# A change to a kernel

A Trainium2 kernel in raw Bass. Each change is traced through the code before it is run; then its result is given, and at the end why.

## The inputs

From the reference program:

~~~python
D_MODEL = 1024
BATCH = 1
SEQ = 256
DEPTH = 2
HEAD_DIM = 64
QBLOCK = 128
ROPE_THETA = 10000.0
PLE_DIM = 256
LN_EPS = 1e-5
RMS_EPS = 1e-6
NEG = -1e30
BIG = 1e30
A_HEADS = 8
IDX_HEADS = 8
IDX_DIM = 64
DSA_TOPK_MAX = 256
B_HEADS = 8
CMP_LEN = 32
CMP_STRIDE = 16
SEL_LEN = 32
SEL_BLOCKS_MAX = 8
WINDOW = 512
C_HEADS = 16
FORGET_BIAS_INIT = 3.0
N_EXPERTS = 64
TOP_K = 8
N_GROUPS = 8
TOPK_GROUPS = 4
D_EXPERT = 256
ROUTED_SCALE = 2.5
EXPERT_BLOCK = 256
N_EVEN = (DEPTH + 1) // 2
N_ODD = DEPTH // 2
ALPHA = (2.0 * DEPTH) ** 0.25
BETA = (8.0 * DEPTH) ** -0.25
MIX_A = A_HEADS * HEAD_DIM
MIX_B = B_HEADS * HEAD_DIM
MIX_EVEN = MIX_A + MIX_B
MIX_ODD = C_HEADS * HEAD_DIM
EVEN_SPLITS = (MIX_A, HEAD_DIM, HEAD_DIM, IDX_HEADS * IDX_DIM, IDX_DIM, IDX_HEADS, MIX_B, 6 * HEAD_DIM, 3 * B_HEADS)
EVEN_COLS = sum(EVEN_SPLITS)
ODD_SPLITS = (MIX_ODD, MIX_ODD, MIX_ODD, C_HEADS)
ODD_COLS = sum(ODD_SPLITS)
kernel_name = 'hybrid_dsa_nsa_fox_moe_trunk'
~~~

The reference program's inputs, by name, type and shape:

~~~text
x: float32 [1, 256, 1024]
p: float32 [2, 1, 256, 256]
ev_w_in: float32 [1, 1024, 2144]
ev_b_gate: float32 [1, 24]
ev_cmp_pos_k: float32 [1, 32, 64]
ev_cmp_w1_k: float32 [1, 2048, 64]
ev_cmp_w2_k: float32 [1, 64, 64]
ev_cmp_pos_v: float32 [1, 32, 64]
ev_cmp_w1_v: float32 [1, 2048, 64]
ev_cmp_w2_v: float32 [1, 64, 64]
ev_w_o: float32 [1, 1024, 1024]
od_w_in: float32 [1, 1024, 3088]
od_b_f: float32 [1, 16]
od_w_o: float32 [1, 1024, 1024]
ln1_g: float32 [2, 1024]
ln1_b: float32 [2, 1024]
ln2_g: float32 [2, 1024]
ln2_b: float32 [2, 1024]
router_w: float32 [2, 1024, 64]
router_bias: float32 [2, 64]
exp_w1: float32 [2, 64, 1024, 256]
exp_w3: float32 [2, 64, 1024, 256]
exp_w2: float32 [2, 64, 256, 1024]
sh_w1: float32 [2, 1024, 256]
sh_w3: float32 [2, 1024, 256]
sh_w2: float32 [2, 256, 1024]
ple_w_gate: float32 [2, 1024, 1024]
ple_w_proj: float32 [2, 256, 1024]
ple_norm_g: float32 [2, 1024]
~~~

## The kernel

This version passes the check below. Parts that the changes do not touch are left out, as marked.

~~~python
from contextlib import ExitStack
import numpy as np
import concourse.bass as bass
from concourse import mybir
ALU = mybir.AluOpType
ACT = mybir.ActivationFunctionType
F32 = mybir.dt.float32
AX_X = mybir.AxisListType.X
P = 128
D = 1024
DC = D // P
SEQ = 256
NT = SEQ // P
# ... lines 14 to 23 left out
FOX_HEADS = 16
# ... lines 25 to 28 left out
N_CMP = (SEQ - CMP_LEN) // CMP_STRIDE + 1
CMP_PAD = 16
NE = 64
TOP_E = 8
N_GROUPS = 8
TOP_GROUPS = 4
FE = 256
ROUTED_SCALE = 2.5
QA, KA, VA, QI, KI, WI, QB, KC, VC, KS, VS, KW, VW, GB = (
# ... lines 38 to 43 stand in the diff
UNROLL = 4
C_ID = 0
C_CAUSAL = C_ID + P
C_TRI = C_CAUSAL + SEQ
C_COS = C_TRI + 2 * SEQ
C_SIN = C_COS + NT * 32
C_CCOS = C_SIN + NT * 32
C_CSIN = C_CCOS + 32
C_CBIAS = C_CSIN + 32
C_CVALID = C_CBIAS + NT * CMP_PAD
# ... lines 54 to 60 stand in the diff
    t = np.zeros((P, C_END), np.float32)
    r = np.arange(P)
    t[:, C_ID:C_ID + P] = np.eye(P)
    t[:, C_CAUSAL + P:C_CAUSAL + SEQ] = np.where(r[None, :] > r[:, None], NEG, 0.0)
    for c in range(NT):
        tok, pos = c * P + r, np.arange(SEQ)
        t[:, C_TRI + c * SEQ:C_TRI + (c + 1) * SEQ] = tok[:, None] <= pos[None, :]
    inv = 1.0 / (10000.0 ** (np.arange(0, HD, 2, dtype=np.float32) / HD))
    ang = np.arange(SEQ, dtype=np.float32)[:, None] * inv.astype(np.float32)[None, :]
    cos, sin = np.cos(ang), np.sin(ang)
    last = np.arange(N_CMP) * CMP_STRIDE + CMP_LEN - 1
    for c in range(NT):
        t[:, C_COS + 32 * c:C_COS + 32 * c + 32] = cos[c * P:(c + 1) * P]
        t[:, C_SIN + 32 * c:C_SIN + 32 * c + 32] = sin[c * P:(c + 1) * P]
        ok = np.zeros((P, CMP_PAD), bool)
        ok[:, :N_CMP] = last[None, :] <= (c * P + r)[:, None]
        t[:, C_CBIAS + CMP_PAD * c:C_CBIAS + CMP_PAD * (c + 1)] = np.where(ok, 0.0, NEG)
        t[:, C_CVALID + CMP_PAD * c:C_CVALID + CMP_PAD * (c + 1)] = ok
    t[:N_CMP, C_CCOS:C_CCOS + 32] = cos[last]
    t[:N_CMP, C_CSIN:C_CSIN + 32] = sin[last]
    for c in range(CMP_PAD):
        t[c, C_REP + c:C_REP + P:CMP_PAD] = 1.0
    for s in range(HEADS):
        t[s * CMP_PAD:(s + 1) * CMP_PAD, C_BD + slot_head(s)] = 1.0
# ... lines 85 to 90 stand in the diff
        def sb(name, *shape):
            return ctx.enter_context(nc.sbuf_tensor(name, [P, *shape], F32))
        sems = {}
        def sem(name):
            if name not in sems:
                sems[name] = ctx.enter_context(nc.semaphore(name))
            return sems[name]
        ps = ctx.enter_context(nc.psum_tensor("ps", [P, 8, 512], F32))
        ring = sb("ring", RING, SLOT)
        const = sb("const", C_END)
        x_tok = sb("x_tok", NT, D)
        xT = sb("xT", DC, SEQ)
        proj = sb("proj", NT, EVEN_COLS)
        qkT = sb("qkT", 17, SEQ)
        roped = sb("roped", NT, 2048)
        pT = sb("pT", 2, 1024)
        o_tok = sb("o_tok", NT, D)
        gb_row = sb("gb_row", 2, D)
        router_w = sb("router_w", DC, NE)
        router_b = sb("router_b", NE)
        p_tok = sb("p_tok", NT, PLE)
        bgate = sb("bgate", 24)
        fox_b = sb("fox_b", FOX_HEADS)
# ... lines 114 to 124 stand in the diff
        small_pT = small[:, 768:1024].rearrange("p (t n) -> p t n", t=NT)
        v_bd = pT[:, 0, 0:512]
        v_fox = proj[:, :, :].rearrange("p t n -> p (t n)")[:, 0:NT * D].rearrange("p (t n) -> p t n", t=NT)
        logf = small[:, 64:64 + NT * FOX_HEADS].rearrange("p (t n) -> p t n", t=NT)
        aug_k = small[:, 256:512]
# ... lines 130 to 138 stand in the diff
        coef_h = rows[:, 32:40]
        mean_var = rows[:, 40:42]
        rstd = rows[:, 42:43]
        ple_ss = rows[:, 43:45]
        best8 = rows[:, 48:56]
        gscore = rows[:, 56:64]
        gmask0 = rows[:, 64:72]
        gmax = rows[:, 72:136].rearrange("p (g e) -> p g e", g=8)
        gate_sig = rows[:, 136:184]
        cmp_m = rows[:, 184:200]
        fox_t = rows[:, 200:232]
        fox_zb = rows[:, 232:264]
        sb_ = rows[:, 264:328]
# ... lines 152 to 158 left out
        ident = const[:, C_ID:C_ID + P]
        block = ctx.enter_context(nc.Block())
        items = []
        def static_item(parts, release):
            items.append((parts, release))
        def piece(w, c0, c1):
            n = c1 - c0
            return ((0, DC * n), (DC, n), w.rearrange("(p c) n -> p c n", c=DC)[:, :, c0:c1])
        proj_pieces = {
            0: [(c, min(c + PIECE, EVEN_COLS)) for c in range(0, EVEN_COLS, PIECE)],
            1: [(3 * D, ODD_COLS)] + [(c, c + PIECE) for c in range(0, 3 * D, PIECE)],
        }
        first_item = {}
        shared_item = {}
        for L in range(DEPTH):
            w_in = a["ev_w_in"][0] if L % 2 == 0 else a["od_w_in"][0]
            w_o = a["ev_w_o"][0] if L % 2 == 0 else a["od_w_o"][0]
            first_item[L] = len(items)
            for n, (c0, c1) in enumerate(proj_pieces[L % 2]):
                static_item([piece(w_in, c0, c1)], ("proj_mm", L, n))
# ... lines 179 to 187 stand in the diff
        def release_value(rel):
            what, L, n = rel
            if what == "proj_mm":
# ... lines 191 to 198 stand in the diff
        for k, (parts, _) in enumerate(items):
# ... lines 200 to 205 stand in the diff
            eng.wait_ge(w_loaded[k % RING], loaded[k])
        UP_N = DC * FE
        DOWN0 = 2 * UP_N
        def ffn_views(slot):
            w1 = ring[:, slot, 0:UP_N].rearrange("p (c f) -> p c f", c=DC)
            w3 = ring[:, slot, UP_N:2 * UP_N].rearrange("p (c f) -> p c f", c=DC)
            w2 = ring[:, slot, DOWN0:DOWN0 + 2 * D].rearrange("p (c n) -> p c n", c=2)
            return w1, w3, w2
        @block.sync
        def _(sp):
            def ffn_load(slot, w1, w3, w2):
                up = "(p c) f -> p (c f)"
# ... lines 218 to 223 stand in the diff
                k = first_item[L]
                e0 = shared_item[L] + 1
                end = e0 + NE + 3
                while k < end:
# ... lines 228 to 237 stand in the diff
                    parts = items[k][0]
                    if parts == "shared":
                        ffn_load(k % RING, a["sh_w1"][L], a["sh_w3"][L], a["sh_w2"][L])
                    elif parts == "expert":
                        e = k - e0
                        ffn_load(k % RING, a["exp_w1"][L, e], a["exp_w3"][L, e], a["exp_w2"][L, e])
                    else:
                        for (lo, hi), (c, n), src in parts:
                            sp.dma_start(slot_view(k, n, c), src).then_inc(w_loaded[k % RING], 16)
                    k += 1
            for t in range(NT):
                sp.wait_ge(sem(f"ple_out{DEPTH - 1}"), t + 1)
                sp.dma_start(out[0, t * P:(t + 1) * P, :], x_tok[:, t, :]).then_inc(sem("out_stored"), 16)
            sp.wait_ge(sem("out_stored"), 16 * NT)
        @block.gpsimd
        def _(pool):
# ... lines 254 to 264 left out
            for L in range(DEPTH):
                if L:
                    pool.wait_ge(sem(f"router_mm{L - 1}"), NT)
                    pool.wait_ge(sem(f"router_dve{L - 1}"), NT)
                    pool.wait_ge(sem(f"pT_tp{L - 1}"), NT)
                pool.dma_start(router_w[:, :, :], a["router_w"][L].rearrange("(p c) n -> p c n", c=DC)).then_inc(sem("layer_loaded"), 16)
# ... lines 271 to 276 stand in the diff
                    pool.dma_start(gb_row[:, 1, :], a[b or g][L].partition_broadcast(P)).then_inc(sem("gb_loaded"), 16)
        UNITS = {0: [("sel", t, g) for t in range(NT) for g in range(2)]
                 + [("win", t, g) for t in range(NT) for g in range(2)]
                 + [("dsa", t, g) for t in range(NT) for g in range(2)],
                 1: [("fox", t, g) for t in range(NT) for g in range(4)]}
        BRANCH = {"sel": (20, 28, VS), "win": (20, 30, VW), "dsa": (0, 8, VA)}
# ... lines 283 to 287 left out
        def _(pe):
# ... lines 289 to 298 left out
            def attention(L):
                units = UNITS[L % 2]
                for u in range(len(units) + 2):
                    if u < len(units):
                        what, t, g = units[u]
# ... lines 304 to 306 left out
                        for s, h in enumerate(unit_slots(g)):
# ... lines 308 to 315 left out
                            else:
                                q0, k0, _ = BRANCH[what]
# ... lines 318 to 320 left out
                    if 1 <= u <= len(units):
                        v = u - 1
                        what, t, g = units[v]
# ... lines 324 to 333 left out
                    if u >= 2:
                        v = u - 2
                        what, t, g = units[v]
# ... lines 337 to 350 left out
            for L in range(DEPTH):
# ... lines 352 to 360 left out
                if L % 2 == 0:
                    for j, (c0, c1) in enumerate(proj_pieces[0]):
# ... lines 363 to 365 left out
                        for t in range(NT):
                            if j >= 2:
                                pe.wait_ge(sem(f"proj_t{t}_{L}"), j - 1)
# ... lines 369 to 372 left out
                    for m in range(4):
                        pe.wait_ge(sem(f"roped{L}"), (1, 3, 4, 5)[m])
# ... lines 375 to 432 left out
                else:
# ... lines 434 to 441 left out
                    for j in range(4):
# ... lines 443 to 445 left out
                        for half in range(2):
                            if j >= 2:
                                pe.wait_ge(sem(f"proj_t{half}_{L}"), j - 1)
# ... lines 449 to 459 left out
                    for j in range(2):
# ... lines 461 to 463 left out
                        for t in range(NT):
                            pe.wait_ge(sem(f"proj_t{t}_{L}"), j + 3)
# ... lines 466 to 480 left out
                for n in range(2):
                    k = shared_item[L] - 2 + n
                    wait_item(pe, k)
                    w = slot_view(k, PIECE, DC)
                    for t in range(NT):
                        for c in range(DC):
                            ins = pe.matmul(ps[:, 4 + 2 * t + n, :], xT[:, c, t * P:(t + 1) * P], w[:, c, :],
                                            start=(c == 0), stop=(c == DC - 1))
                        ins.then_inc(sem(f"wo_mm{L}"), 1)
                transpose_x(3 * L + 1, x_tok, lambda t: pe.wait_ge(sem(f"ln1_out{L}"), t + 1))
                wait_xT(3 * L + 1)
                pe.wait_ge(sem("layer_loaded"), 48 * (L + 1))
                for t in range(NT):
                    for c in range(DC):
                        ins = pe.matmul(ps[:, 4 + t, 0:NE], xT[:, c, t * P:(t + 1) * P], router_w[:, c, :],
# ... lines 496 to 535 stand in the diff
                        ins = pe.transpose(ps[:, 4, c * SEQ + t * P:c * SEQ + (t + 1) * P], p_tok[:, t, c::2], ident)
                    ins.then_inc(sem(f"pT_tp{L}"), 1)
                pe.wait_ge(sem(f"pT_done{L}"), 1)
                wait_item(pe, kp)
                w = slot_view(kp, D, 2)
                for t in range(NT):
                    for half in range(2):
                        for c in range(2):
                            ins = pe.matmul(ps[:, 4 + 2 * t + half, :], ple_pT[:, c, t * P:(t + 1) * P],
                                            w[:, c, half * PIECE:(half + 1) * PIECE], start=(c == 0), stop=(c == 1))
                    ins.then_inc(sem(f"ple_mm{L}"), 1)
                transpose_x(3 * L + 2, x_tok, lambda t: pe.wait_ge(sem(f"ln2_out{L}"), t + 1))
# ... lines 548 to 558 left out
        def _(act):
            def copy_T(name, count):
                for t in range(NT):
                    act.wait_ge(sem("xT_tp"), count + t + 1)
                    act.activation(xT[:, 0:4, t * P:(t + 1) * P],
                                   ps[:, 2 * t, :].rearrange("p (c n) -> p c n", c=4),
                                   ACT.Copy).then_inc(sem(name), 1)
            def attention(L):
                units = UNITS[L % 2]
                for u in range(len(units) + 1):
                    if u < len(units):
                        what, t, g = units[u]
# ... lines 571 to 577 left out
                    if u >= 1:
# ... lines 579 to 584 left out
                        act.activation(pT[:, v % 2, 0:n], ps[:, 4:6, :].rearrange("p b n -> p (b n)")[:, 0:n],
                                       ACT.Copy).then_inc(sem(f"pT_copied{L}"), 1)
            rs_count = [0]
            def rsqrt_guess():
                rs_count[0] += 1
                act.wait_ge(sem("var_ready"), rs_count[0])
                act.activation(rstd, var_eps, ACT.Ln).then_inc(sem("var_ln"), 1)
                act.wait_ge(sem("var_ln"), rs_count[0])
                act.activation(rstd, rstd, ACT.Exp, scale=-0.5).then_inc(sem("rstd_guess"), 1)
            tp = 0
            for L in range(DEPTH):
                copy_T("xT_act", tp)
                tp += NT
                if L % 2 == 0:
# ... lines 599 to 603 left out
                    for need, s, d in dups[0:2]:
                        act.wait_ge(sem(f"roped{L}"), (need + 1 if need == 1 else 3))
                        act.activation(roped[:, :, d * HD:(d + 1) * HD], roped[:, :, s * HD:(s + 1) * HD], ACT.Copy)\
                           .then_inc(sem(f"dup{L}"), 1)
                    for m in range(4):
                        if m == 3:
                            for need, s, d in dups[2:4]:
                                act.wait_ge(sem(f"roped{L}"), 5)
# ... lines 612 to 614 left out
                        act.activation(qkT[:, 4 * m:4 * m + 4, :],
                                       ps[:, 2 * (m % 2):2 * (m % 2) + 2, :].rearrange("p b (c n) -> p (b c) n", c=2),
                                       ACT.Copy).then_inc(sem(f"qkT_copied{L}"), 1)
# ... lines 618 to 626 left out
                    act.activation(small_pT, ps[:, 4, 0:SEQ], ACT.Copy).then_inc(sem("cmp_pT_copied"), 1)
# ... lines 628 to 634 left out
                else:
# ... lines 636 to 645 left out
                    for j in range(2):
                        act.wait_ge(sem(f"proj_mm{L}"), NT + 8 + 2 * j + 1)
                        act.activation(v_fox[:, 0, j * PIECE:(j + 1) * PIECE], ps[:, 2 * j, :], ACT.Copy)\
# ... lines 649 to 651 left out
                tp += NT
                rsqrt_guess()
                rsqrt_guess()
                copy_T("xT_act", tp)
                tp += NT
# ... lines 657 to 675 stand in the diff
                rsqrt_guess()
                for t in range(NT):
                    act.wait_ge(sem(f"ple_mm{L}"), t + 1)
                    act.activation(roped[:, t, 0:D], ps[:, 4 + 2 * t:6 + 2 * t, :], ACT.Square,
# ... lines 680 to 690 left out
        def _(dve):
            step = [0]
            rs_count = [0]
            chain = sem("dve_step")
            def seq(ins):
                step[0] += 1
                ins.then_inc(chain, 1)
                dve.wait_ge(chain, step[0])
# ... lines 699 to 713 left out
            def attention(L):
                units = UNITS[L % 2]
                for u in range(len(units) + 2):
                    if u < len(units):
                        what, t, g = units[u]
# ... lines 719 to 734 left out
                    if u >= 2 and u % 2 == 1:
                        v = u - 2
                        what, t, g = units[v]
# ... lines 738 to 764 left out
            def rsqrt(v, scale, eps):
                rs_count[0] += 1
                dve.tensor_scalar(var_eps, v, scale, eps, ALU.mult, ALU.add).then_inc(sem("var_ready"), 1)
# ... lines 768 to 771 left out
            def layer_norm(L, which, other):
                j = 3 * L + which - 1
                for t in range(NT):
                    for half in range(2):
                        xs = x_tok[:, t, half * PIECE:(half + 1) * PIECE]
                        if which == 1:
                            dve.wait_ge(sem(f"wo_mm{L}"), NT * half + t + 1)
# ... lines 779 to 790 left out
            for L in range(DEPTH):
                copy_T("xT_dve", tp)
                tp += NT
                if L % 2 == 0:
# ... lines 795 to 800 left out
                    for groups in (((QA, 8, 0),), ((KA, 1, 8),), ((QI, 9, 10),), ((QB, 8, 20),), ((KS, 1, 28), (KW, 1, 30))):
                        for src, n, dst in groups:
                            for t in range(NT):
# ... lines 804 to 807 left out
                                if t == NT - 1 and (src, n, dst) == groups[-1]:
                                    ins.then_inc(sem(f"roped{L}"), 1)
                                else:
                                    seq(ins)
                        dve.wait_ge(sem(f"roped{L}"), 1) if groups[0][0] == QA else None
                    dve.wait_ge(sem(f"roped{L}"), 5)
# ... lines 814 to 833 left out
                    dve.tensor_tensor(gate_sig.rearrange("p (t n) -> p t n", t=NT), proj[:, :, GB:GB + 24],
                                      bgate[:, :].unsqueeze(1).to_broadcast([P, NT, 24]), ALU.add).then_inc(sem("gate_z"), 1)
# ... lines 836 to 856 left out
                    for t in range(NT):
                        sc = cmp_s[:, t, :].rearrange("p (s c) -> p s c", s=8)
                        dve.tensor_tensor(sc, sc, const[:, C_CVALID + t * CMP_PAD:C_CVALID + (t + 1) * CMP_PAD]
                                          .unsqueeze(1).to_broadcast([P, 8, CMP_PAD]), ALU.mult).then_inc(sem("cmp_p"), 1)
# ... lines 861 to 864 left out
                    for t in range(NT):
# ... lines 866 to 870 left out
                        dve.tensor_tensor(o_tok[:, t, 512:1024].rearrange("p (h d) -> p h d", h=8),
                                          ps[:, 6 + t, :].rearrange("p (h d) -> p h d", h=8),
                                          coef_h.unsqueeze(2).to_broadcast([P, 8, HD]), ALU.mult).then_inc(sem("cmp_out"), 1)
# ... lines 874 to 896 left out
                else:
# ... lines 898 to 906 left out
                    dve.tensor_tensor(logf.rearrange("p t n -> p (t n)"), z, fox_t, ALU.subtract).then_inc(sem("logf"), 1)
# ... lines 908 to 931 left out
                for t in range(NT):
                    s = sig[:, t, :]
                    dve.wait_ge(sem("router_e"), NT * L + t + 1)
# ... lines 935 to 940 left out
                    seq(dve.tensor_tensor(gscore, gmax[:, :, 0], gmax[:, :, 1], ALU.add))
# ... lines 942 to 944 left out
                    seq(dve.tensor_scalar(gscore, gscore, TAKEN, 1.0, ALU.is_equal, ALU.subtract))
                    gm = gscore.unsqueeze(2).to_broadcast([P, 8, 8])
                    seq(dve.tensor_scalar(gmask0, gscore, 1.0, None, ALU.add))
                    g0 = gmask0.unsqueeze(2).to_broadcast([P, 8, 8])
                    sb3 = sb_.rearrange("p (g e) -> p g e", g=8)
                    seq(dve.tensor_tensor(sb3, sb3, g0, ALU.mult))
                    seq(dve.scalar_tensor_tensor(sb3, gm, -NEG, sb3, ALU.mult, ALU.add))
# ... lines 952 to 993 stand in the diff
                for t in range(NT):
                    dve.wait_ge(sem(f"ple_sq{L}"), t + 1)
                    rsqrt(ple_ss[:, t:t + 1], 1.0 / D, RMS_EPS)
                    dve.wait_ge(sem("gb_loaded"), 32 * (3 * L + 3))
                    seq(dve.scalar_tensor_tensor(y_acc[:, t, :], ps[:, 4 + 2 * t:6 + 2 * t, :].rearrange("p b n -> p (b n)"),
                                                 rstd, gb_row[:, 0, :], ALU.mult, ALU.mult))
                    dve.engine_nop().then_inc(sem("gb_used"), 1)
                for t in range(NT):
                    dve.wait_ge(sem(f"ple_sig{L}"), t + 1)
                    seq(dve.tensor_tensor(y_acc[:, t, :], y_acc[:, t, :], roped[:, t, 0:D], ALU.mult))
                    seq(dve.tensor_tensor(x_tok[:, t, :], x_tok[:, t, :], y_acc[:, t, :], ALU.add))
# ... lines 1005 to 1024 left out
~~~

## The check

Each version is built for the chip and then run in the instruction-level simulator with its race detector on. The run must end, and the outputs must be finite and agree with the reference within bounds. A version can fail by a data race, a semaphore race, a deadlock, NaN or inf, wrong values, a read of memory that it has not written, or a refusal by the build. The simulator fills memory that was never written with NaN and refuses most reads of bytes that still belong to an earlier tile.

## Change 1, to the kernel above

~~~diff
--- before.py
+++ after.py
@@ -38,6 +38,9 @@
     0, 512, 576, 640, 1152, 1216, 1224, 1736, 1800, 1864, 1928, 1992, 2056, 2120)
 EVEN_COLS = 2144
 ODD_COLS = 3 * D + FOX_HEADS
+SLOTS = 64
+PAIRS = NE // 2
+LAG = 4
 RING = 4
 SLOT = 6144
 PIECE = 512
@@ -54,7 +57,8 @@
 C_REP = C_CVALID + NT * CMP_PAD
 C_BD = C_REP + P
 C_DELTA = C_BD + HEADS
-C_END = C_DELTA + FOX_HEADS // 2
+C_IOTA = C_DELTA + FOX_HEADS // 2
+C_END = C_IOTA + SLOTS
 def slot_head(s):
     return 2 * (s % 4) + s // 4
 def constant_table():
@@ -85,6 +89,7 @@
     for h in range(FOX_HEADS):
         t[64 * (h % 2) + h, C_DELTA + h // 2] = 1.0
         t[64 * (h % 2) + 32 + h, C_DELTA + h // 2] = -1.0
+    t[:, C_IOTA:C_IOTA + SLOTS] = np.arange(SLOTS)
     return t
 def build_trunk(nc, a, out):
     with ExitStack() as ctx:
@@ -114,11 +119,13 @@
         small = sb("small", 1024)
         stats = sb("stats", NT, 2, 6)
         selbias = sb("selbias", NT, SEQ)
-        gates = sb("gates", NT, 1 + NE)
+        gates = sb("gates", NT, NE)
+        rows = sb("rows", 512)
+        over_int = ctx.enter_context(nc.sbuf_tensor("over_int", [P, 1], mybir.dt.int32))[:, :]
         scores = roped[:, :, :].rearrange("p t n -> p (t n)").rearrange("p (u n) -> p u n", u=4)
         cmp_w1 = o_tok[:, :, :].rearrange("p t n -> p (t n)").rearrange("p (l f) -> p l f", l=CMP_LEN)
-        h_silu = roped[:, 0, 0:1024].rearrange("p (b n) -> p b n", b=2)
-        h_gated = roped[:, 1, 0:1024].rearrange("p (b n) -> p b n", b=2)
+        h_silu_all = roped[:, 0, 0:512]
+        h_all = roped[:, 0, 512:1024]
         y_acc = o_tok
         cmp_blk = selbias[:, :, :].rearrange("p t n -> p (t n)")[:, 0:CMP_LEN * N_CMP].rearrange("p (l c) -> p l c", l=CMP_LEN)
         cmp_s = small[:, 512:768].rearrange("p (t n) -> p t n", t=NT)
@@ -130,9 +137,21 @@
         proj_flat = proj[:, :, :].rearrange("p t n -> p (t n)")
         aug_q = proj_flat[:, NT * D:NT * D + 8 * SEQ].rearrange("p (h n) -> p h n", h=8)
         aug_d = small[:, 512:768]
+        yT = proj_flat[:, 0:1024].rearrange("p (c n) -> p c n", c=DC)
+        y_pair = proj_flat[:, 1024:2048]
+        xe = proj_flat[:, 2048:3072].rearrange("p (b c n) -> p b c n", b=2, c=DC)
+        sel = proj_flat[:, 3072:3584].rearrange("p (b t n) -> p b t n", b=2, t=NT)
+        selg = proj_flat[:, 3584:3840].rearrange("p (t n) -> p t n", t=NT)
+        selT = roped[:, 0, 1024:1536].rearrange("p (b n) -> p b n", b=2)
+        h_silu = roped[:, 0, 1536:1792].rearrange("p (b n) -> p b n", b=2)
+        h_exp = roped[:, 0, 1792:2048].rearrange("p (b n) -> p b n", b=2)
+        chosen = roped[:, 1, 0:128].rearrange("p (t n) -> p t n", t=NT)
+        place = roped[:, 1, 128:256].rearrange("p (t n) -> p t n", t=NT)
+        gates_over = roped[:, 1, 256:384].rearrange("p (t n) -> p t n", t=NT)
+        over_row = rows[:, 490:491]
+        over_all = rows[:, 491:492]
         ple_pT = pT[:, 0, 0:512].rearrange("p (c n) -> p c n", c=2)
         relu_buf = pT[:, 1, 0:512].rearrange("p (b n) -> p b n", b=2)
-        rows = sb("rows", 512)
         neg_max = rows[:, 0:8].rearrange("p (u s) -> p u s", u=2)
         denom = rows[:, 8:24].rearrange("p (u s) -> p u s", u=2)
         coef = rows[:, 24:32]
@@ -179,9 +198,9 @@
             for n in range(2):
                 static_item([piece(w_o, n * PIECE, (n + 1) * PIECE)], ("wo_mm", L, n))
             shared_item[L] = len(items)
-            items.append(("shared", ("moe_down", L, 0)))
+            items.append(("shared", ("shared_down", L, 0)))
             for e in range(NE):
-                items.append(("expert", ("moe_down", L, e + 1)))
+                items.append(("expert", ("exp_down", L, e)))
             static_item([((0, 2 * D), (2, D), a["ple_w_proj"][L].rearrange("(p c) n -> p c n", c=2))], ("ple_mm", L, 0))
             for n in range(2):
                 static_item([piece(a["ple_w_gate"][L], n * PIECE, (n + 1) * PIECE)], ("ple_mm", L, 1 + n))
@@ -191,8 +210,10 @@
                 return sem(f"proj_mm{L}"), NT * (n + 1)
             if what == "wo_mm":
                 return sem(f"wo_mm{L}"), NT * (n + 1)
-            if what == "moe_down":
-                return sem("moe_down"), L * (NE + 1) + n + 1
+            if what == "shared_down":
+                return sem("shared_down"), L + 1
+            if what == "exp_down":
+                return sem("exp_down"), L * NE + n + 1
             return sem(f"ple_mm{L}"), NT * (n + 1)
         loaded = []
         total = [0] * RING
@@ -200,6 +221,8 @@
             total[k % RING] += 16 * (3 if parts in ("shared", "expert") else len(parts))
             loaded.append(total[k % RING])
         w_loaded = [sem(f"w_loaded{s}") for s in range(RING)]
+        def pair_of(e):
+            return e // 2
         def slot_view(k, n, c):
             return ring[:, k % RING, 0:c * n].rearrange("p (c n) -> p c n", c=c)
         def wait_item(eng, k):
@@ -218,6 +241,12 @@
                 sp.dma_start(ring[:, slot, 0:UP_N], w1.rearrange(up, c=DC)).then_inc(w_loaded[slot], 16)
                 sp.dma_start(ring[:, slot, UP_N:2 * UP_N], w3.rearrange(up, c=DC)).then_inc(w_loaded[slot], 16)
                 sp.dma_start(ring[:, slot, DOWN0:DOWN0 + 2 * D], w2.rearrange(up, c=2)).then_inc(w_loaded[slot], 16)
+            def over_load(L, e):
+                up = "(p c) f -> p (c f)"
+                done = sem(f"over_loaded{L}")
+                sp.dma_start(ring[:, 0, 0:UP_N], a["exp_w1"][L, e].rearrange(up, c=DC)).then_inc(done, 16)
+                sp.dma_start(ring[:, 0, UP_N:2 * UP_N], a["exp_w3"][L, e].rearrange(up, c=DC)).then_inc(done, 16)
+                sp.dma_start(ring[:, 0, DOWN0:DOWN0 + 2 * D], a["exp_w2"][L, e].rearrange(up, c=2)).then_inc(done, 16)
             sp.dma_start(x_tok[:, :, :], a["x"][0].rearrange("(t p) n -> p t n", p=P)).then_inc(sem("x_loaded"), 16)
             sp.dma_start(const[:, :], a["const"]).then_inc(sem("const_loaded"), 16)
             for L in range(DEPTH):
@@ -228,10 +257,19 @@
                     if k == e0 + UNROLL:
                         with sp.Fori(1, NE // UNROLL) as i:
                             for u in range(UNROLL):
-                                sp.wait_ge(sem("moe_down"), i * UNROLL + (L * (NE + 1) + 2 + u - RING))
+                                sp.wait_ge(sem("exp_down"), i * UNROLL + (L * NE + 1 + u - RING))
                                 e = i * UNROLL + u
                                 ffn_load((e0 + u) % RING, a["exp_w1"][L, e], a["exp_w3"][L, e], a["exp_w2"][L, e])
                         k = e0 + NE
+                        sp.wait_ge(sem("over_flag"), L + 1)
+                        flag = sp.value_load(over_int[0:1, 0:1], min_val=0, max_val=1)
+                        with sp.If(flag > 0):
+                            sp.wait_ge(sem("exp_down"), (L + 1) * NE)
+                            over_load(L, 0)
+                            with sp.Fori(1, NE) as e:
+                                sp.wait_ge(sem(f"over_added{L}"), e)
+                                over_load(L, e)
+                            sp.wait_ge(sem(f"over_added{L}"), NE)
                         continue
                     if k >= RING:
                         sp.wait_ge(*release_value(items[k - RING][1]))
@@ -271,6 +309,9 @@
                 pool.dma_start(router_b[:, :], a["router_bias"][L].partition_broadcast(P)).then_inc(sem("layer_loaded"), 16)
                 pool.dma_start(p_tok[:, :, :], a["p"][L, 0].rearrange("(t p) n -> p t n", p=P)).then_inc(sem("layer_loaded"), 16)
                 for n, (g, b) in enumerate((("ln1_g", "ln1_b"), ("ln2_g", "ln2_b"), ("ple_norm_g", None))):
+                    if n == 1:
+                        pool.wait_ge(sem("place_max"), L + 1)
+                        pool.partition_all_reduce(over_all, over_row, P, bass.bass_isa.ReduceOp.max).then_inc(sem("place_all"), 1)
                     if 3 * L + n:
                         pool.wait_ge(sem("gb_used"), NT * (3 * L + n))
                     pool.dma_start(gb_row[:, 0, :], a[g][L].partition_broadcast(P)).then_inc(sem("gb_loaded"), 16)
@@ -496,40 +537,130 @@
                                         start=(c == 0), stop=(c == DC - 1))
                     ins.then_inc(sem(f"router_mm{L}"), 1)
                 pe.wait_ge(sem(f"router_dve{L}"), NT)
-                base = L * (NE + 1)
-                def up(n, par, slot):
+                ks = shared_item[L]
+                def up_all(slot):
                     w1, w3, _ = ffn_views(slot)
                     for b, w in enumerate((w1, w3)):
                         for f in range(2):
                             for c in range(DC):
-                                ins = pe.matmul(ps[:, 4 + 2 * par + b, f * SEQ:(f + 1) * SEQ], w[:, c, f::2],
+                                ins = pe.matmul(ps[:, 4 + b, f * SEQ:(f + 1) * SEQ], w[:, c, f::2],
                                                 xT[:, c, :], start=(c == 0), stop=(c == DC - 1))
-                    ins.then_inc(sem("moe_up"), 1)
-                def down(n, par, slot):
+                    return ins
+                def down_all(slot):
                     _, _, w2 = ffn_views(slot)
-                    pe.wait_ge(sem("moe_h"), n + 1)
-                    if base or not isinstance(n, int) or n >= 1:
-                        pe.wait_ge(sem("moe_added"), n)
                     for t in range(NT):
                         for half in range(2):
                             for f in range(2):
-                                ins = pe.matmul(ps[:, 2 * t + half, :], h_gated[:, par, f * SEQ + t * P:f * SEQ + (t + 1) * P],
+                                ins = pe.matmul(ps[:, 2 * t + half, :], h_all[:, f * SEQ + t * P:f * SEQ + (t + 1) * P],
                                                 w2[:, f, half * PIECE:(half + 1) * PIECE], start=(f == 0), stop=(f == 1))
-                    ins.then_inc(sem("moe_down"), 1)
-                ks = shared_item[L]
+                    return ins
                 wait_item(pe, ks)
-                up(base, 0, ks % RING)
-                with pe.Fori(0, NE // UNROLL) as i:
-                    for u in range(UNROLL):
+                pe.wait_ge(sem("router_e"), NT * (L + 1))
+                up_all(ks % RING).then_inc(sem("shared_up"), 1)
+                pe.wait_ge(sem(f"router_dve{L}"), NT)
+                for t in range(NT):
+                    for c in range(t + 1):
+                        ins = pe.matmul(ps[:, 6 + t, 0:NE], const[:, C_TRI + c * SEQ + t * P:C_TRI + c * SEQ + (t + 1) * P],
+                                        chosen[:, c, :], start=(c == 0), stop=(c == t))
+                ins.then_inc(sem("place_mm"), 1)
+                pe.wait_ge(sem("shared_h"), L + 1)
+                down_all(ks % RING).then_inc(sem("shared_down"), 1)
+                E0, M0 = L * NE, L * PAIRS
+                def gather(e, par, pair_par):
+                    pe.wait_ge(sem("sel_built"), pair_of(e) + (M0 + 1))
+                    pe.wait_ge(sem("xe_copied"), e + E0) if not (L == 0 and isinstance(e, int) and e == 0) else None
+                    for c in range(DC):
+                        for t in range(NT):
+                            ins = pe.matmul(ps[:, 0, c * SLOTS:(c + 1) * SLOTS], x_tok[:, t, c::DC],
+                                            sel[:, pair_par, t, par * SLOTS:(par + 1) * SLOTS], start=(t == 0), stop=(t == NT - 1))
+                    ins.then_inc(sem("gathered"), 1)
+                def exp_up(e, par, slot):
+                    w1, w3, _ = ffn_views(slot)
+                    pe.wait_ge(sem("xe_copied"), e + (E0 + 1))
+                    if not (L == 0 and isinstance(e, int) and e == 0):
+                        pe.wait_ge(sem("exp_h"), e + E0)
+                    for b, w in enumerate((w1, w3)):
+                        for f in range(2):
+                            for c in range(DC):
+                                ins = pe.matmul(ps[:, 1 + b, f * SLOTS:(f + 1) * SLOTS], w[:, c, f::2],
+                                                xe[:, par, c, :], start=(c == 0), stop=(c == DC - 1))
+                    ins.then_inc(sem("exp_up"), 1)
+                def exp_down(e, par, slot, first):
+                    _, _, w2 = ffn_views(slot)
+                    pe.wait_ge(sem("exp_h"), e + (E0 + 1))
+                    if not (L == 0 and first):
+                        pe.wait_ge(sem("y_copied"), e + E0)
+                    if par == 1:
+                        pe.wait_ge(sem("selT_copied"), pair_of(e) + (M0 + 1))
+                    for c in range(DC):
+                        for f in range(2):
+                            ins = pe.matmul(ps[:, 3, c * SLOTS:(c + 1) * SLOTS], w2[:, f, c * P:(c + 1) * P],
+                                            h_exp[:, par, f * SLOTS:(f + 1) * SLOTS], start=(f == 0), stop=(f == 1))
+                    ins.then_inc(sem("exp_down"), 1)
+                def sel_transpose(m):
+                    pe.wait_ge(sem("selg_built"), m + (M0 + 1))
+                    pe.wait_ge(sem("y_copied"), 2 * m + (E0 + 1))
+                    for t in range(NT):
+                        ins = pe.transpose(ps[:, 3, t * P:(t + 1) * P], selg[:, t, :], ident)
+                    ins.then_inc(sem("selT_tp"), 1)
+                def y_transpose(m, first):
+                    pe.wait_ge(sem("y_copied"), 2 * m + (E0 + 2))
+                    if not (L == 0 and first):
+                        pe.wait_ge(sem("yp_copied"), m + M0)
+                    for c in range(DC):
+                        ins = pe.transpose(ps[:, 4 + c // 4, (c % 4) * P:(c % 4 + 1) * P], yT[:, c, :], ident)
+                    ins.then_inc(sem("y_tp"), 1)
+                def scatter(m, t, pair_par, first):
+                    if t == 0:
+                        pe.wait_ge(sem("yp_copied"), m + (M0 + 1))
+                        pe.wait_ge(sem("selT_copied"), m + (M0 + 1))
+                    if not (L == 0 and first and t == 0):
+                        pe.wait_ge(sem("y_added"), 2 * m + (2 * M0 + t))
+                    for half in range(2):
+                        ins = pe.matmul(ps[:, 6 + half, :], selT[:, pair_par, t * P:(t + 1) * P],
+                                        y_pair[:, half * PIECE:(half + 1) * PIECE], start=True, stop=True)
+                    ins.then_inc(sem("scattered"), 1)
+                def pe_step(i, u):
+                    e = i * UNROLL + u
+                    m = i * (UNROLL // 2) + u // 2
+                    const_i = isinstance(i, int)
+                    if not const_i or e < NE:
                         slot = (ks + 1 + u) % RING
                         pe.wait_ge(w_loaded[slot], i * 48 + loaded[ks + 1 + u])
-                        if u % 2 == 0 and base == 0:
-                            pe.wait_ge(sem("moe_h"), i * UNROLL + (base + u))
-                        else:
-                            pe.wait_ge(sem("moe_h"), i * UNROLL + (base + u))
-                        up(None, (u + 1) % 2, slot)
-                        down(i * UNROLL + (base + u), u % 2, (ks + u) % RING)
-                down(base + NE, NE % 2, (ks + NE) % RING)
+                        exp_up(e, u % 2, slot)
+                    if u % 2 == 0 and (not const_i or 1 <= m <= PAIRS):
+                        sel_transpose(m - 1)
+                    if u % 2 == 1 and (not const_i or 1 <= m <= PAIRS):
+                        y_transpose(m - 1, const_i and m == 1)
+                    if not const_i or e + 1 < NE:
+                        gather(e + 1, (u + 1) % 2, ((u + 1) // 2) % 2)
+                    if not const_i or 1 <= e <= NE:
+                        exp_down(e - 1, (u + 1) % 2, (ks + u) % RING, const_i and e == 1)
+                    if u % 2 == 0 and (not const_i or 2 <= m <= PAIRS + 1):
+                        scatter(m - 2, 1, (u // 2) % 2, const_i and m == 2)
+                    if u % 2 == 1 and (not const_i or 1 <= m <= PAIRS):
+                        scatter(m - 1, 0, (u // 2 + 1) % 2, const_i and m == 1)
+                pe.wait_ge(sem("shared_added"), L + 1)
+                gather(0, 0, 0)
+                for u in range(UNROLL):
+                    pe_step(0, u)
+                with pe.Fori(1, NE // UNROLL - 1) as i:
+                    for u in range(UNROLL):
+                        pe_step(i, u)
+                for u in range(UNROLL):
+                    pe_step(NE // UNROLL - 1, u)
+                for u in range(LAG - 1):
+                    pe_step(NE // UNROLL, u)
+                pe.wait_ge(sem("over_flag"), L + 1)
+                flag = pe.value_load(over_int[0:1, 0:1], min_val=0, max_val=1)
+                with pe.If(flag > 0):
+                    pe.wait_ge(sem("y_added"), 2 * (M0 + PAIRS))
+                    with pe.Fori(0, NE) as e:
+                        pe.wait_ge(sem(f"over_loaded{L}"), 48 * e + 48)
+                        up_all(0).then_inc(sem(f"over_up{L}"), 1)
+                        pe.wait_ge(sem(f"over_h{L}"), e + 1)
+                        down_all(0).then_inc(sem(f"over_down{L}"), 1)
+                    pe.wait_ge(sem(f"over_added{L}"), NE)
                 kp = ks + 1 + NE
                 for t in range(NT):
                     for c in range(2):
@@ -657,19 +788,68 @@
                 for t in range(NT):
                     act.wait_ge(sem(f"router_mm{L}"), t + 1)
                     act.activation(sig[:, t, :], ps[:, 4 + t, 0:NE], ACT.Exp, scale=-1.0).then_inc(sem("router_e"), 1)
-                base = L * (NE + 1)
-                def silu(n, par, first=False):
-                    act.wait_ge(sem("moe_up"), n + 1)
-                    if not first:
-                        act.wait_ge(sem("moe_h"), n - 1)
-                    act.activation(h_silu[:, par, :], ps[:, 4 + 2 * par, :], ACT.Silu).then_inc(sem("moe_silu"), 1)
-                silu(base, 0, first=True)
-                silu(base + 1, 1, first=(base == 0))
-                with act.Fori(0, NE // UNROLL - 1) as i:
+                act.wait_ge(sem("shared_up"), L + 1)
+                act.activation(h_silu_all, ps[:, 4, :], ACT.Silu).then_inc(sem("shared_silu"), 1)
+                E0, M0 = L * NE, L * PAIRS
+                def xe_copy(e, par):
+                    act.wait_ge(sem("gathered"), e + (E0 + 1))
+                    if E0 or not isinstance(e, int) or e >= 2:
+                        act.wait_ge(sem("exp_up"), e + (E0 - 1))
+                    act.activation(xe[:, par, :, :], ps[:, 0, :].rearrange("p (c n) -> p c n", c=DC), ACT.Copy)\
+                       .then_inc(sem("xe_copied"), 1)
+                def silu(e, par):
+                    act.wait_ge(sem("exp_up"), e + (E0 + 1))
+                    if E0 or not isinstance(e, int) or e >= 2:
+                        act.wait_ge(sem("exp_h"), e + (E0 - 1))
+                    act.activation(h_silu[:, par, :], ps[:, 1, 0:2 * SLOTS], ACT.Silu).then_inc(sem("exp_silu"), 1)
+                def y_copy(e, par):
+                    act.wait_ge(sem("exp_down"), e + (E0 + 1))
+                    if par == 0 and (M0 or not isinstance(e, int) or e >= 2):
+                        act.wait_ge(sem("y_tp"), pair_of(e) + M0)
+                    act.activation(yT[:, :, par * SLOTS:(par + 1) * SLOTS],
+                                   ps[:, 3, :].rearrange("p (c n) -> p c n", c=DC), ACT.Copy).then_inc(sem("y_copied"), 1)
+                def selT_copy(m, pair_par):
+                    act.wait_ge(sem("selT_tp"), m + (M0 + 1))
+                    if M0 or not isinstance(m, int) or m >= 2:
+                        act.wait_ge(sem("scattered"), 2 * m + (2 * M0 - 2))
+                    act.activation(selT[:, pair_par, :], ps[:, 3, 0:SEQ], ACT.Copy).then_inc(sem("selT_copied"), 1)
+                def yp_copy(m):
+                    act.wait_ge(sem("y_tp"), m + (M0 + 1))
+                    if M0 or not isinstance(m, int) or m >= 1:
+                        act.wait_ge(sem("scattered"), 2 * m + 2 * M0)
+                    act.activation(y_pair, ps[:, 4:6, :], ACT.Copy).then_inc(sem("yp_copied"), 1)
+                def act_step(i, u):
+                    e = i * UNROLL + u
+                    m = i * (UNROLL // 2) + u // 2
+                    const_i = isinstance(i, int)
+                    if u % 2 == 0 and (not const_i or 1 <= m <= PAIRS):
+                        pass
+                    if not const_i or e < NE:
+                        silu(e, u % 2)
+                    if u % 2 == 0 and (not const_i or 1 <= m <= PAIRS):
+                        selT_copy(m - 1, (u // 2 + 1) % 2)
+                    if u % 2 == 1 and (not const_i or 1 <= m <= PAIRS):
+                        yp_copy(m - 1)
+                    if not const_i or e + 1 < NE:
+                        xe_copy(e + 1, (u + 1) % 2)
+                    if not const_i or 1 <= e <= NE:
+                        y_copy(e - 1, (u + 1) % 2)
+                xe_copy(0, 0)
+                for u in range(UNROLL):
+                    act_step(0, u)
+                with act.Fori(1, NE // UNROLL - 1) as i:
                     for u in range(UNROLL):
-                        silu(i * UNROLL + (base + 2 + u), u % 2)
-                for u in range(UNROLL - 1):
-                    silu(base + NE - 2 + u, u % 2)
+                        act_step(i, u)
+                for u in range(UNROLL):
+                    act_step(NE // UNROLL - 1, u)
+                for u in range(LAG - 1):
+                    act_step(NE // UNROLL, u)
+                act.wait_ge(sem("over_flag"), L + 1)
+                flag = act.value_load(over_int[0:1, 0:1], min_val=0, max_val=1)
+                with act.If(flag > 0):
+                    with act.Fori(0, NE) as e:
+                        act.wait_ge(sem(f"over_up{L}"), e + 1)
+                        act.activation(h_silu_all, ps[:, 4, :], ACT.Silu).then_inc(sem(f"over_silu{L}"), 1)
                 act.wait_ge(sem(f"pT_tp{L}"), NT)
                 act.activation(ple_pT, ps[:, 4, :], ACT.Copy).then_inc(sem(f"pT_done{L}"), 1)
                 rsqrt_guess()
@@ -952,42 +1132,100 @@
                     seq(dve.max(best8, sb_))
                     seq(dve.match_replace(sb_, best8, sb_, TAKEN))
                     seq(dve.tensor_scalar(sb_, sb_, TAKEN, None, ALU.is_equal))
-                    g1 = gates[:, t, 1:1 + NE]
+                    g1 = gates[:, t, :]
+                    seq(dve.tensor_copy(chosen[:, t, :], sb_))
                     seq(dve.tensor_tensor(g1, s, sb_, ALU.mult))
                     seq(dve.tensor_reduce(rstd, g1, AX_X, ALU.add))
                     seq(dve.reciprocal(rstd, rstd))
-                    seq(dve.tensor_scalar(g1, g1, rstd, ROUTED_SCALE, ALU.mult, ALU.mult))
-                    seq(dve.memset(gates[:, t, 0:1], 1.0))
-                    dve.memset(y_acc[:, t, :], 0.0).then_inc(sem(f"router_dve{L}"), 1)
-                dve.wait_ge(sem(f"router_dve{L}"), NT)
-                base = L * (NE + 1)
-                def gate_h(n, par, first=False):
-                    dve.wait_ge(sem("moe_silu"), n + 1)
-                    if not first:
-                        dve.wait_ge(sem("moe_down"), n - 1)
-                    dve.tensor_tensor(h_gated[:, par, :], h_silu[:, par, :], ps[:, 5 + 2 * par, :], ALU.mult)\
-                       .then_inc(sem("moe_h"), 1)
-                def add_y(n, col):
-                    dve.wait_ge(sem("moe_down"), n + 1)
-                    if not isinstance(n, int) or n >= 1:
-                        dve.wait_ge(sem("moe_added"), n)
-                    for t in range(NT):
-                        ins = dve.scalar_tensor_tensor(y_acc[:, t, :], ps[:, 2 * t:2 * t + 2, :].rearrange("p b n -> p (b n)"), gates[:, t, col],
-                                                       y_acc[:, t, :], ALU.mult, ALU.add)
-                    ins.then_inc(sem("moe_added"), 1)
-                gate_h(base, 0, first=True)
-                gate_h(base + 1, 1, first=(base == 0))
-                with dve.Fori(0, NE // UNROLL - 1) as i:
+                    dve.tensor_scalar(g1, g1, rstd, ROUTED_SCALE, ALU.mult, ALU.mult).then_inc(sem(f"router_dve{L}"), 1)
+                    dve.wait_ge(sem(f"router_dve{L}"), t + 1)
+                dve.wait_ge(sem("place_mm"), L + 1)
+                for t in range(NT):
+                    ins = dve.tensor_tensor(place[:, t, :], ps[:, 6 + t, 0:NE], chosen[:, t, :], ALU.mult)
+                seq(ins)
+                seq(dve.tensor_scalar(place, place, 1.0, None, ALU.subtract))
+                dve.tensor_reduce(over_row, place, mybir.AxisListType.XY, ALU.max).then_inc(sem("place_max"), 1)
+                seq(dve.scalar_tensor_tensor(gates_over, place, float(SLOTS), gates[:, :, :], ALU.is_ge, ALU.mult))
+                dve.wait_ge(sem("shared_silu"), L + 1)
+                dve.tensor_tensor(h_all, h_silu_all, ps[:, 5, :], ALU.mult).then_inc(sem("shared_h"), 1)
+                E0, M0 = L * NE, L * PAIRS
+                def sel_build(m, pair_par):
+                    if M0 or not isinstance(m, int) or m >= 2:
+                        dve.wait_ge(sem("gathered"), 2 * m + (E0 - 2))
+                        dve.wait_ge(sem("selg_built"), m + (M0 - 1))
+                    cols = slice(0, 2) if isinstance(m, int) and m == 0 else (slice(2 * m, 2 * m + 2) if isinstance(m, int) else bass.ds(2 * m, 2))
+                    for t in range(NT):
+                        ins = dve.tensor_tensor(sel[:, pair_par, t, :].rearrange("p (e s) -> p e s", e=2),
+                                                place[:, t, cols].unsqueeze(2).to_broadcast([P, 2, SLOTS]),
+                                                const[:, C_IOTA:C_IOTA + SLOTS].unsqueeze(1).to_broadcast([P, 2, SLOTS]),
+                                                ALU.is_equal)
+                    ins.then_inc(sem("sel_built"), 1)
+                def selg_build(m, pair_par):
+                    dve.wait_ge(sem("sel_built"), m + (M0 + 1))
+                    if M0 or not isinstance(m, int) or m >= 1:
+                        dve.wait_ge(sem("selT_tp"), m + M0)
+                    cols = slice(2 * m, 2 * m + 2) if isinstance(m, int) else bass.ds(2 * m, 2)
+                    for t in range(NT):
+                        ins = dve.tensor_tensor(selg[:, t, :].rearrange("p (e s) -> p e s", e=2),
+                                                sel[:, pair_par, t, :].rearrange("p (e s) -> p e s", e=2),
+                                                gates[:, t, cols].unsqueeze(2).to_broadcast([P, 2, SLOTS]), ALU.mult)
+                    ins.then_inc(sem("selg_built"), 1)
+                def gate_h(e, par):
+                    dve.wait_ge(sem("exp_silu"), e + (E0 + 1))
+                    if E0 or not isinstance(e, int) or e >= 2:
+                        dve.wait_ge(sem("exp_down"), e + (E0 - 1))
+                    dve.tensor_tensor(h_exp[:, par, :], h_silu[:, par, :], ps[:, 2, 0:2 * SLOTS], ALU.mult)\
+                       .then_inc(sem("exp_h"), 1)
+                def add_y(m, t):
+                    dve.wait_ge(sem("scattered"), 2 * m + (2 * M0 + t + 1))
+                    if M0 or not isinstance(m, int) or m >= 1:
+                        dve.wait_ge(sem("y_added"), 2 * m + (2 * M0 + t - 1))
+                    dve.tensor_tensor(y_acc[:, t, :], ps[:, 6:8, :].rearrange("p b n -> p (b n)"), y_acc[:, t, :], ALU.add)\
+                       .then_inc(sem("y_added"), 1)
+                def dve_step(i, u):
+                    e = i * UNROLL + u
+                    m = i * (UNROLL // 2) + u // 2
+                    const_i = isinstance(i, int)
+                    if not const_i or e < NE:
+                        gate_h(e, u % 2)
+                    if u % 2 == 1 and (not const_i or m < PAIRS):
+                        selg_build(m, (u // 2) % 2)
+                    if u % 2 == 1 and (not const_i or m + 2 < PAIRS):
+                        sel_build(m + 2, (u // 2) % 2)
+                    if u % 2 == 0 and (not const_i or 2 <= m <= PAIRS + 1):
+                        add_y(m - 2, 1)
+                    if u % 2 == 1 and (not const_i or 1 <= m <= PAIRS):
+                        add_y(m - 1, 0)
+                sel_build(0, 0)
+                sel_build(1, 1)
+                dve.wait_ge(sem("place_all"), L + 1)
+                dve.tensor_scalar(over_int, over_all, float(SLOTS), None, ALU.is_ge).then_inc(sem("over_flag"), 1)
+                dve.wait_ge(sem("shared_down"), L + 1)
+                for t in range(NT):
+                    ins = dve.tensor_copy(y_acc[:, t, :], ps[:, 2 * t:2 * t + 2, :].rearrange("p b n -> p (b n)"))
+                ins.then_inc(sem("shared_added"), 1)
+                dve.wait_ge(sem("shared_added"), L + 1)
+                for u in range(UNROLL):
+                    dve_step(0, u)
+                with dve.Fori(1, NE // UNROLL - 1) as i:
                     for u in range(UNROLL):
-                        add_y(i * UNROLL + (base + u), bass.ds(i * UNROLL + u, 1))
-                        gate_h(i * UNROLL + (base + 2 + u), u % 2)
-                for u in range(UNROLL - 1):
-                    n = NE - UNROLL + u
-                    add_y(base + n, slice(n, n + 1))
-                    gate_h(base + n + 2, u % 2)
-                for n in (NE - 1, NE):
-                    add_y(base + n, slice(n, n + 1))
-                dve.wait_ge(sem("moe_added"), base + NE + 1)
+                        dve_step(i, u)
+                for u in range(UNROLL):
+                    dve_step(NE // UNROLL - 1, u)
+                for u in range(LAG - 1):
+                    dve_step(NE // UNROLL, u)
+                dve.wait_ge(sem("y_added"), 2 * (M0 + PAIRS))
+                flag = dve.value_load(over_int[0:1, 0:1], min_val=0, max_val=1)
+                with dve.If(flag > 0):
+                    with dve.Fori(0, NE) as e:
+                        dve.wait_ge(sem(f"over_silu{L}"), e + 1)
+                        dve.tensor_tensor(h_all, h_silu_all, ps[:, 5, :], ALU.mult).then_inc(sem(f"over_h{L}"), 1)
+                        dve.wait_ge(sem(f"over_down{L}"), e + 1)
+                        for t in range(NT):
+                            ins = dve.scalar_tensor_tensor(y_acc[:, t, :], ps[:, 2 * t:2 * t + 2, :].rearrange("p b n -> p (b n)"),
+                                                           gates_over[:, t, bass.ds(e, 1)], y_acc[:, t, :], ALU.mult, ALU.add)
+                        ins.then_inc(sem(f"over_added{L}"), 1)
+                    dve.wait_ge(sem(f"over_added{L}"), NE)
                 layer_norm(L, 2, lambda t, half: y_acc[:, t, half * PIECE:(half + 1) * PIECE])
                 copy_T("xT_dve", tp)
                 tp += NT
~~~

### Trace

1. Hunks in order.
- Constants SLOTS=64, PAIRS=32, LAG=4; the `C_IOTA` columns and their fill.
- `gates` shrinks to NE columns, `rows` moves up, `over_int` is new; views are laid on `roped`, `proj_flat` and `rows`.
- Releases become `shared_down` and `exp_down`.
- sync: `over_load`, the `exp_down` loop, a flag-guarded overflow pass.
- gpsimd: `partition_all_reduce` between gain loads.
- PE: shared expert in banks 4-5 and 0-3, `place_mm` in 6-7, pipeline with gather in 0, up in 1-2, down and selT in 3, y_transpose in 4-5, scatter in 6-7.
- ACT: the matching copies and silu.
- DVE: place, sel, selg, gate, add, overflow.

2. Space. ring 98304, const 1360*4=5440, x_tok, xT, pT, o_tok and gb_row 8192 each, proj 17152, qkT 17408, roped 16384, router_w 2048, router_b 256, p_tok 2048, bgate 96, fox_b 64, small 4096, stats 96, selbias 2048, gates 512, rows 2048, over_int 4: 208964 bytes. The Trainium skill's SBUF page gives about 208 KiB usable, 212992 bytes. Growth is about 250 bytes, so the printed sum fits. Lines 152 to 158 are left out.

3. Views. yT 0:1024, y_pair to 2048, xe to 3072 (2*8*64), sel to 3584 (2*2*128), selg to 3840, inside 4288. roped row 0 ends at h_exp 2048. No two overlap. `sig` is defined in left-out lines; its clearance from `chosen` and the silu buffer is not visible.

4. Arithmetic. `place_mm` for t=1 sums c=0,1 of the triangle, so the count is inclusive; times `chosen`, minus 1, gives 0-based ranks, and -1 for unchosen, which matches no iota value. Ranks of 64 and above go to `gates_over`. Gather contracts tokens with `x_tok[:, t, c::DC]`, giving d=8p+c, the order of w1 in "(p c) f". Down writes d=128c+p; the transposes restore natural order. Values agree.

5. Does sync reload a slot too early? Trip i=1, u=0, L=0 waits `exp_down` >= 4+1-4 = 1, so expert 0 is done before expert 4 lands in its slot. i=15, u=3 waits 60, expert 59 done. For L=1, 64 is added. PE waits `i * 48 + loaded[...]`, three DMAs of 16 each. Consistent. `over_load` uses slot 0 only after all `exp_down`, and sync leaves the branch after the last `over_added`.

6. First trips for deadlock. DVE: sel_build(0), sel_build(1), place_all, shared_down, copy, `shared_added`. PE: shared_down, then waits `shared_added`, gather(0). Pool waits `place_max`, produced before. No cycle. PE step 0: exp_up(0) needs xe_copied 1; gather(1) needs xe_copied 1. Step 1: exp_up(1) needs xe_copied 2 and exp_h 1; exp_down(0) needs exp_h 1. Step 2: sel_transpose(0) needs selg_built 1 (DVE step 1) and y_copied 1 (ACT step 1); exp_down(1) needs selT_copied 1, which ACT step 2 gives before y_copy(1). Step 3: y_transpose(0) needs y_copied 2; gather(4) needs sel_built 3, built in DVE step 1 after gathered 2; scatter(0,0) needs yp_copied 1. All are reachable.

7. Middle trip i=1. u=0: m=2, sel_transpose(1), exp_down(3) waits selT_copied 2, scatter(0,1) waits y_added 1, which DVE step 3 `add_y(0,0)` gives. u=1: yp_copy(1) waits scattered 2, so y_pair is free. Parity: scatter(m-1,0) at u=1 takes selT half 1, m-1 being odd. sel_build(m+2) at u=1 takes half 0 after gathered 2m+2 and selg_built m+1. Buffers are protected.

8. Inside the pipeline, bank reuse: gather(e) waits xe_copied >= e (bank 0); exp_up(e) waits exp_h >= e (1, 2); exp_down waits y_copied, and selT_copied on odd e (3); y_transpose waits yp_copied (4, 5); scatter(m,t) waits `2 * m + (2 * M0 + t)` adds (6, 7). Each write follows the reader of the previous contents. `e // 2` on a register expression: the Trainium skill does not say; no refusal is shown.

9. DVE reads `over_int` after waiting y_added rather than over_flag. Those adds follow the flag write on DVE's own queue; the PSUM page calls that queue strict FIFO, and the increments sit on later instructions. For sync, PE and ACT the wait is on over_flag itself. No failure follows from this place.

10. Last trip. i=15 ends at e=63; the tail i=16 runs u=0..2. u=0: sel_transpose(31), exp_down(63), scatter(30,1). u=1: y_transpose(31), scatter(31,0). u=2: m=33, scatter(31,1), which waits y_added >= 63 (L=0) and writes banks 6 and 7. DVE's `add_y(31, 1)` then reads `ps[:, 6:8, :]` and makes y_added 64. ACT ends with y_copy(63) and yp_copy(31). Counts are complete.

11. Who next writes banks 6 and 7, and does it wait for that read? After the tail PE waits `over_flag` and loads the flag. The wait `pe.wait_ge(sem("y_added"), 2 * (M0 + PAIRS))` stands inside `with pe.If(flag > 0):`. With flag 0 PE goes on to the p_tok transposes into bank 4, waits `pT_done`, then `wait_item(pe, kp)`, then writes `ps[:, 4 + 2 * t + half, :]`: for t=1 banks 6 and 7.

12. Could one of those waits carry the order indirectly? `pT_done` comes from ACT after `pT_tp`, which PE itself gave; ACT's tail waits are selT_tp, exp_down, y_tp, scattered and over_flag, none from DVE's last add. `wait_item(kp)` rests on sync, which waited `release_value(items[k - RING])`, exp_down of expert 61, and over_flag, set before the expert steps began. The ln2_out wait comes only after the ple matmuls. So nothing makes PE wait for y_added 64. The removed code had waited `moe_h` in the last down, which covered the last gate_h read of bank 5 or 7.

13. Does the flag save it? It needs some expert with more than 64 of 256 tokens, where the mean is 256*8/64 = 32. It would have to be set in both layers. The usual case is 0, and the unordered pair is then on the path: DVE reads banks 6-7 while PE's next writes to them are free to start. The PSUM page makes same-bank access by two engines a collision, with no arbitration.

14. Weighing: arithmetic, counts and pipeline waits close. The fault met first is at the exit of the expert pipeline, layer 0: `add_y(31, 1)` against the ple projection matmul of t=1 in banks 6 and 7, ordered only when overflow occurs. The forecast is a data race reported on PSUM.

Verdict before the run: it fails with a data race (chance of passing: 12 in 100).

### Result

The version failed with a data race.

~~~text
PsumBankConflict: PSUM bank conflict (core 0): PE WRITE(ps) and the earlier DVE READ(ps) both use PSUM bank 6, partitions 0-31, and nothing orders them: the earlier instruction is DVE instruction #586 and engine PE is only synchronized with DVE instructions through #585.
Prior Instruction I-5653 : DVE TensorTensor wait:S[y_added]>=62 out=[dt.float32@o_tok_set+1024:[[2048, 128], [1, 1024]]] in=[dt.float32@ps_set+3072:[[4096, 128], [1, 1024]], dt.float32@o_tok_set+1024:[[2048, 128], [1, 1024]]] op=AluOpType.add  update:S[y_added]++1
Current Instruction I-2171 :  PE Matmult out=[dt.float32@ps_set+3072:[[4096, 128], [1, 512]]] in=[dt.float32@ring_set:[[24576, 128], [1, 512]], dt.float32@pT_set+128:[[2048, 128], [1, 128]]] start_tensor_calc=True stop_tensor_calc=False tile_size=(128, 128) tile_position=(0, 0) 
~~~

## Trying a fix

Step 11 found this fault, and step 14 forecast it: DVE #586, the TensorTensor waiting for `y_added` >= 62, is `add_y(31, 1)`; PE I-2171 is the ple matmul of t=1, half=0 in bank 6. The `y_added` wait must run whatever the flag is.

~~~diff
--- before.py
+++ after.py
@@ -654,6 +654,6 @@
                 pe.wait_ge(sem("over_flag"), L + 1)
                 flag = pe.value_load(over_int[0:1, 0:1], min_val=0, max_val=1)
+                pe.wait_ge(sem("y_added"), 2 * (M0 + PAIRS))
                 with pe.If(flag > 0):
-                    pe.wait_ge(sem("y_added"), 2 * (M0 + PAIRS))
                     with pe.Fori(0, NE) as e:
                         pe.wait_ge(sem(f"over_loaded{L}"), 48 * e + 48)
~~~

PE now waits for `y_added` 64 in layer 0 and 128 in layer 1 on both paths, so both reads of banks 6 and 7 precede the ple matmuls. DVE's last adds need only scatters already issued, so no cycle arises, and no space is added. The risk is a later fault that the conflict hid, in left-out lines or layer 1; the printed reuses of `roped` and `over_int` appear ordered. Chance of passing: 82 in 100.

The patched version passed the check.

The pass confirms that the last `add_y` lacked an order; the patched version was not run on a chip. The patch cures that, but DVE's last adds can no longer overlap the `p_tok` transposes into bank 4, which PE now issues after the wait. The wait could stand just before the t=1 ple matmuls; that was not run. The forecast's "need only scatters already issued" is false: `add_y` also waits for earlier `y_added` counts. No run shows that the overflow branch was taken.

## Why change 1 failed

The deciding rule, in the message and the Trainium skill's PSUM page, is that two engines on one bank and quadrant need ordering, reads included. Before the change, `add_y` read banks 0 to 3, and the last `down` waited on `moe_h`, after the reads of banks 5 and 7.

On a chip an overlap raises `PSUM_COLLISION` and can spoil data; whether these two overlap in time is not run.

The trace in hindsight. Steps 11 and 12 decided it: the conditional wait, and no indirect order through ACT or sync. One false detail, in step 12: "exp_down of expert 61". The item `RING` = 4 before `kp` is expert 60; 61 is the semaphore value waited for. The conclusion stands, since neither depends on the last add.

Step 13's "The usual case is 0" was a guess about the data; the failing run settles it for layer 0, because a taken branch would have waited for all 64 adds. The patched version passes with step 9's flag read and step 8's `e // 2` unchanged, which settles those for the build and simulator only. Steps 2 and 3 rested partly on left-out lines.

To carry over. When a pipeline's last PSUM reader is awaited only inside a runtime `If`, check the path that skips it: another engine's next access to the same bank and quadrant must be ordered after that last read on every path, by a wait of its own or through other waits.
